# Cross-attention key/value weight staging and value tiles moved into existing pools

A Trainium2 kernel in Tile, reviewed for correctness before it was run.

## The reference

~~~python
import math
import jax, jax.numpy as jnp
from jax import lax
import numpy as np
D_MODEL = 1024
BATCH = 1
SEQ = 512
DEPTH = 1
CHUNK = 64
Q_BLOCK = 128
MEM_LEN = 256
HEAD_DIM = 64
BR_W = 512
N_BRANCH = 4
A_HEADS = BR_W // (2 * HEAD_DIM)
F_HEADS = BR_W // HEAD_DIM
CONV_W = BR_W
CONV_K = 31
SC_W = BR_W
SC_K = 3
IN_COLS = 3 * BR_W + (3 * BR_W + F_HEADS) + 2 * CONV_W + 3 * SC_W
X_HEADS = 4
X_HEAD_DIM = 128
X_W = X_HEADS * X_HEAD_DIM
D_FF = 2816
FFN_K = 3
EPS = 1e-6
kernel_name = "hybrid_parallel_gated_streaming_encoder"
def _rms_norm(x, g):
    xf = x.astype(jnp.float32)
    y = xf * lax.rsqrt(jnp.mean(xf * xf, axis=-1, keepdims=True) + EPS)
    return (y * g.astype(jnp.float32)).astype(x.dtype)
def _layer_norm(x, g, b):
    xf = x.astype(jnp.float32)
    mu = jnp.mean(xf, axis=-1, keepdims=True)
    var = jnp.mean(jnp.square(xf - mu), axis=-1, keepdims=True)
    y = (xf - mu) * lax.rsqrt(var + EPS)
    return (y * g.astype(jnp.float32) + b.astype(jnp.float32)).astype(x.dtype)
def _dwconv_causal(x, w):
    K, C = w.shape
    return lax.conv_general_dilated(x, w[:, None, :].astype(x.dtype), window_strides=(1,),
                                    padding=[(K - 1, 0)], dimension_numbers=('NWC', 'WIO', 'NWC'),
                                    feature_group_count=C)
def _diff_attention(q, k, v, lam, t_pos):
    B, S, H = q.shape[:3]
    nb = S // Q_BLOCK
    scale = HEAD_DIM ** -0.5
    qb = q.reshape(B, nb, Q_BLOCK, H, 2, HEAD_DIM).transpose(1, 0, 2, 3, 4, 5)
    tq = t_pos.reshape(nb, Q_BLOCK)
    k_chunk = t_pos // CHUNK
    def one(args):
        q_blk, tq_blk = args
        s = jnp.einsum('bqhcd,bkhcd->bhcqk', q_blk, k, preferred_element_type=jnp.float32) * scale
        mask = k_chunk[None, :] <= (tq_blk // CHUNK)[:, None]
        p = jax.nn.softmax(jnp.where(mask, s, -jnp.inf), axis=-1)
        a = p[:, :, 0] - lam * p[:, :, 1]
        return jnp.einsum('bhqk,bkhe->bqhe', a.astype(v.dtype), v)
    o = lax.map(one, (qb, tq))
    return o.transpose(1, 0, 2, 3, 4).reshape(B, S, H, 2 * HEAD_DIM)
def _forgetting_attention(q, k, v, log_f, t_pos):
    B, S, H = q.shape[:3]
    nb = S // Q_BLOCK
    scale = HEAD_DIM ** -0.5
    c = jnp.cumsum(log_f.astype(jnp.float32), axis=1)
    c_k = c.transpose(0, 2, 1)
    qb = q.reshape(B, nb, Q_BLOCK, H, HEAD_DIM).transpose(1, 0, 2, 3, 4)
    cb = c.reshape(B, nb, Q_BLOCK, H).transpose(1, 0, 3, 2)
    tq = t_pos.reshape(nb, Q_BLOCK)
    def one(args):
        q_blk, c_blk, tq_blk = args
        s = jnp.einsum('bqhd,bkhd->bhqk', q_blk, k, preferred_element_type=jnp.float32) * scale
        s = s + c_blk[..., None] - c_k[:, :, None, :]
        mask = t_pos[None, :] <= tq_blk[:, None]
        p = jax.nn.softmax(jnp.where(mask, s, -jnp.inf), axis=-1)
        return jnp.einsum('bhqk,bkhd->bqhd', p.astype(v.dtype), v)
    o = lax.map(one, (qb, cb, tq))
    return o.transpose(1, 0, 2, 3, 4).reshape(B, S, H * HEAD_DIM)
def setup_inputs(seed: int = 0) -> dict:
    key = jax.random.key(seed)
    ks = iter(jax.random.split(key, 48))
    L, D = DEPTH, D_MODEL
    def nrm(shape, scale):
        return jax.random.normal(next(ks), shape, jnp.float32) * scale
    def gain(shape):
        return 1.0 + nrm(shape, 0.05)
    return {
        "x": nrm((BATCH, SEQ, D), 1.0),
        "mem": nrm((BATCH, MEM_LEN, D), 1.0),
        "norm_mix_pre": gain((L, D)),
        "norm_mix_post": gain((L, D)),
        "w_in": nrm((L, D, IN_COLS), D ** -0.5),
        "b_fgt": 2.0 + nrm((L, F_HEADS), 0.1),
        "lam_q1": nrm((L, HEAD_DIM), 0.1),
        "lam_k1": nrm((L, HEAD_DIM), 0.1),
        "lam_q2": nrm((L, HEAD_DIM), 0.1),
        "lam_k2": nrm((L, HEAD_DIM), 0.1),
        "diff_norm": gain((L, 2 * HEAD_DIM)),
        "b_glu": nrm((L, 2 * CONV_W), 0.02),
        "conv_dw": nrm((L, CONV_K, CONV_W), CONV_K ** -0.5),
        "conv_dw_b": nrm((L, CONV_W), 0.02),
        "conv_ln_g": gain((L, CONV_W)),
        "conv_ln_b": nrm((L, CONV_W), 0.02),
        "sc_w": nrm((L, SC_K, SC_W), SC_K ** -0.5),
        "w_branch": nrm((L, N_BRANCH, BR_W, D), BR_W ** -0.5),
        "w_gate": nrm((L, D, N_BRANCH * D), D ** -0.5),
        "b_gate": nrm((L, N_BRANCH * D), 0.02),
        "w_out": nrm((L, D, D), D ** -0.5),
        "norm_x_pre": gain((L, D)),
        "norm_x_post": gain((L, D)),
        "norm_mem": gain((L, D)),
        "w_xq": nrm((L, D, X_W), D ** -0.5),
        "w_xkv": nrm((L, D, 2 * X_W), D ** -0.5),
        "w_xo": nrm((L, X_W, D), X_W ** -0.5),
        "norm_ffn_pre": gain((L, D)),
        "norm_ffn_post": gain((L, D)),
        "w_up": nrm((L, D, 2 * D_FF), D ** -0.5),
        "ffn_dw": nrm((L, FFN_K, 2 * D_FF), FFN_K ** -0.5),
        "ffn_dw_b": nrm((L, 2 * D_FF), 0.02),
        "w_down": nrm((L, D_FF, D), D_FF ** -0.5),
    }
def reference(x, mem, norm_mix_pre, norm_mix_post, w_in, b_fgt, lam_q1, lam_k1, lam_q2, lam_k2,
              diff_norm, b_glu, conv_dw, conv_dw_b, conv_ln_g, conv_ln_b, sc_w, w_branch, w_gate,
              b_gate, w_out, norm_x_pre, norm_x_post, norm_mem, w_xq, w_xkv, w_xo, norm_ffn_pre,
              norm_ffn_post, w_up, ffn_dw, ffn_dw_b, w_down):
    B, S, D = x.shape
    t_pos = jnp.arange(S, dtype=jnp.int32)
    sizes = [BR_W, BR_W, BR_W, BR_W, BR_W, BR_W, F_HEADS, 2 * CONV_W, SC_W, SC_W, SC_W]
    cuts = [int(v) for v in np.cumsum(sizes)[:-1]]
    for l in range(DEPTH):
        h = _rms_norm(x, norm_mix_pre[l])
        (a_q, a_k, a_v, f_q, f_k, f_v, f_g, c_u, s_x, s_b, s_c) = jnp.split(h @ w_in[l], cuts, axis=-1)
        lambda_init = 0.8 - 0.6 * math.exp(-0.3 * l)
        lam = (jnp.exp(jnp.sum(lam_q1[l].astype(jnp.float32) * lam_k1[l].astype(jnp.float32)))
               - jnp.exp(jnp.sum(lam_q2[l].astype(jnp.float32) * lam_k2[l].astype(jnp.float32))) + lambda_init)
        ya = _diff_attention(a_q.reshape(B, S, A_HEADS, 2, HEAD_DIM), a_k.reshape(B, S, A_HEADS, 2, HEAD_DIM),
                             a_v.reshape(B, S, A_HEADS, 2 * HEAD_DIM), lam, t_pos)
        ya = (_rms_norm(ya, diff_norm[l]) * (1.0 - lambda_init)).reshape(B, S, BR_W)
        log_f = jax.nn.log_sigmoid(f_g.astype(jnp.float32) + b_fgt[l].astype(jnp.float32))
        yf = _forgetting_attention(f_q.reshape(B, S, F_HEADS, HEAD_DIM), f_k.reshape(B, S, F_HEADS, HEAD_DIM),
                                   f_v.reshape(B, S, F_HEADS, HEAD_DIM), log_f, t_pos)
        c_a, c_g = jnp.split(c_u + b_glu[l], 2, axis=-1)
        yc = _dwconv_causal(c_a * jax.nn.sigmoid(c_g), conv_dw[l]) + conv_dw_b[l]
        yc = jax.nn.silu(_layer_norm(yc, conv_ln_g[l], conv_ln_b[l]))
        ys = s_b * _dwconv_causal(s_c * s_x, sc_w[l])
        br = jnp.stack([ya, yf, yc, ys], axis=2)
        proj = jnp.einsum('bsnc,ncd->bsnd', br, w_branch[l])
        gates = jax.nn.sigmoid(h @ w_gate[l] + b_gate[l]).reshape(B, S, N_BRANCH, D)
        mixed = jnp.sum(gates * proj, axis=2) @ w_out[l]
        x = x + _rms_norm(mixed, norm_mix_post[l])
        hx = _rms_norm(x, norm_x_pre[l])
        m = _rms_norm(mem, norm_mem[l])
        xq = (hx @ w_xq[l]).reshape(B, S, X_HEADS, X_HEAD_DIM)
        xk, xv = jnp.split(m @ w_xkv[l], 2, axis=-1)
        xk = xk.reshape(B, MEM_LEN, X_HEADS, X_HEAD_DIM)
        xv = xv.reshape(B, MEM_LEN, X_HEADS, X_HEAD_DIM)
        sx = jnp.einsum('bqhd,bkhd->bhqk', xq, xk, preferred_element_type=jnp.float32) * (X_HEAD_DIM ** -0.5)
        px = jax.nn.softmax(sx, axis=-1).astype(xv.dtype)
        ox = jnp.einsum('bhqk,bkhd->bqhd', px, xv).reshape(B, S, X_W) @ w_xo[l]
        x = x + _rms_norm(ox, norm_x_post[l])
        hf = _rms_norm(x, norm_ffn_pre[l])
        u = _dwconv_causal(hf @ w_up[l], ffn_dw[l]) + ffn_dw_b[l]
        u_g, u_v = jnp.split(u, 2, axis=-1)
        yff = (jax.nn.silu(u_g) * u_v) @ w_down[l]
        x = x + _rms_norm(yff, norm_ffn_post[l])
    return x
_drawn_inputs = setup_inputs
def setup_inputs(seed=0):
    import zlib
    import numpy as np
    out = dict(_drawn_inputs(seed))
    spreads = {}
    factors = {'b_fgt': 40.664,
     'lam_q1': 200.0,
     'lam_k2': 200.0,
     'b_glu': 7.569,
     'conv_dw_b': 4.499,
     'conv_ln_g': 2.99,
     'conv_ln_b': 8.0,
     'b_gate': 8.0,
     'ffn_dw_b': 4.171,
     'diff_norm': 3.879,
     'lam_k1': 8.0}
    for name, (base, spread) in spreads.items():
        noise = np.random.default_rng([zlib.crc32(name.encode()), seed]).standard_normal(out[name].shape)
        drawn = base * np.exp(spread * noise) if base else spread * noise
        out[name] = __import__('jax').numpy.asarray(drawn.astype(out[name].dtype))
    for name, factor in factors.items():
        out[name] = (out[name] * factor).astype(out[name].dtype)
    return out
~~~

## The kernel before

This version passed the check below.

Parts that the change does not touch are left out, as marked.

~~~python
import math
from contextlib import ExitStack
from types import SimpleNamespace
import concourse.bass as bass
import concourse.tile as tile
from concourse import mybir
from concourse._compat import with_exitstack
F32 = mybir.dt.float32
F32R = mybir.dt.float32r
AF = mybir.ActivationFunctionType
ALU = mybir.AluOpType
AX = mybir.AxisListType
PSUM = bass.MemoryType.PSUM
DRAM = bass.MemoryType.DRAM
P = 128
S = 512
D = 1024
NT = S // P
NK = D // P
BR = 512
HD = 64
MEM = 256
DFF = 2816
NF = DFF // P
EPS = 1e-6
WB = 2 * 520
LINE = 256
HALF_SHIFT = 16
BIG = -float(2.0 ** 100)
LAMBDA_INIT = 0.8 - 0.6 * math.exp(-0.3 * 0)
O_AQ, O_AK, O_AV, O_FQ, O_FK, O_FV, O_FG = 0, 512, 1024, 1536, 2048, 2560, 3072
O_CA, O_CG, O_SX, O_SB, O_SC = 3080, 3592, 4104, 4616, 5128
class Background:
# ... lines 34 to 36 left out
    def add(self, gen, name):
        self.queue.append([name, gen, 0.0])
    def step(self, task):
        try:
# ... lines 41 to 46 left out
    def tick(self):
        self.credit = min(self.credit + (self.clock - self.last) * self.rate, 4.0)
        self.last = self.clock
        for task in list(self.queue[:self.width]):
            while self.credit > 0 and task in self.queue and task[2] <= self.clock:
                self.credit -= self.step(task)
    def drain(self, name):
# ... lines 54 to 57 left out
def hybrid_layer(ctx: ExitStack, tc: tile.TileContext, a: dict, out: bass.AP):
    nc = tc.nc
    V, A, G, PE, SP = nc.vector, nc.scalar, nc.gpsimd, nc.tensor, nc.sync
    gp = ctx.enter_context(tc.tile_pool(name="g", bufs=1))
    psum = ctx.enter_context(tc.tile_pool(name="ps", bufs=4, space=PSUM))
    dram = ctx.enter_context(tc.tile_pool(name="dr", bufs=1, space=DRAM))
    turn_of = SimpleNamespace(n=0, shared=True)
    def bank(tag=None):
        if tag is None:
            turn_of.n += 1
            tag = "av" if turn_of.shared and turn_of.n % 2 else "mm"
        return psum.tile([P, 512], F32, tag=tag, name=f"ps_{tag}", bufs=2)
    def share(shared):
# ... lines 71 to 75 left out
    ident = gp.tile([P, P], F32, name="ident")
# ... lines 77 to 79 left out
    nhalf = gp.tile([P, 8], F32, name="nhalf")
    G.memset(nhalf, -0.5)
    small = {n: gp.tile([P, k], F32, name=n) for n, k in (("lam", 1), ("bfg", 8), ("s_dn", 1))}
    ht_tiles = [gp.tile([P, NK, S], F32R, tag=n, name=n) for n in ("hth", "htl")]
    w_tiles, w_used = {}, {"wh": 0, "wl": 0}
    def space(pool, name, n):
        if n:
            pool.tile([P, n // 4], F32, name=name)
    for i in range(8):
        n = ("wh", "wl")[i % 2]
        w_tiles[n, i // 2] = gp.tile([P, WB], F32R, tag=f"{n}{i // 2}", name=n)
        if i == 0:
            small.update((n, gp.tile([P, k], F32, name=n)) for n, k in (("s_b_gate", 32), ("s_b_glu", 8), ("s_ln_g", 4)))
        elif i < 6:
            n = ("fz_raw", "fz", "fe", "fu", "fd")[i - 1]
            small[n] = gp.tile([P, NT * 8], F32, name=n)
            space(gp, f"gap{i}", -4 * WB % LINE - 128)
        elif i == 6:
            space(gp, f"gap{i}", -4 * WB % LINE)
    small.update((n, gp.tile([P, k], F32, name=n)) for n, k in (("cq", NT * 8), ("s_ln_b", 4)))
    space(gp, "gap7", 160)
    def weights_tile(kind):
        i = w_used[kind]
        w_used[kind] += 1
        return w_tiles.pop((kind, i), None) or gp.tile([P, WB], F32R, tag=f"{kind}{i % 4}", name=kind)
# ... lines 105 to 109 left out
            A.activation(hi, ps, AF.Copy if isinstance(scale, float) else AF.Identity, scale=scale)
            V.scalar_tensor_tensor(lo, ps, scale, hi.bitcast(F32), ALU.mult, ALU.subtract)
    def same(ins):
        return ins
    def load_raw(src, shape, order=same, more=False):
        n = int(math.prod(shape[1:]))
        if more and ns.xr:
            raw = ns.xr.tile([P, D], F32, tag="xr", name="xr", bufs=4)
        else:
            raw = gp.tile([P, WB], F32, tag="wr", name="wr", bufs=2)
        t = raw[:, :n]
        order(SP.dma_start(t.rearrange("p (k c) -> p k c", k=shape[1]) if len(shape) == 3 else t, src))
        return raw, shape
    def split_weights(raw, shape, low=V, order=same, shift=0):
        n = int(math.prod(shape[1:]))
        hi, lo = weights_tile("wh"), weights_tile("wl")
# ... lines 126 to 129 left out
        hi, lo = hi[:, shift:shift + n], lo[:, shift:shift + n]
        order(A.copy(hi, raw[:, :n]))
        low.tensor_tensor(lo, raw[:, :n], hi.bitcast(F32), ALU.subtract)
        return view(hi), view(lo)
    def load_weights(src, shape, low=V, order=same, shift=0, more=False):
        return split_weights(*load_raw(src, shape, more=more), low, order, shift)
    def cols(w, c0, n=P, k0=0, nk=NK):
        return w[k0 * P:(k0 + nk) * P, c0:c0 + n].rearrange("(k p) c -> p k c", p=P), [P, nk, n]
    bg = Background(0.7, 2)
    def run_blocks(jobs, ahead=3):
        jobs = iter(jobs)
        pending = []
        def fetch():
            while True:
                job = next(jobs, None)
                if job is None:
                    return
                if job[1] is None:
                    pending.append((job[0]() if callable(job[0]) else job[0] or (), job[2]))
                else:
                    pending.append((load_weights(*job[:2], *job[3:]), job[2]))
                if job[0] is not None:
                    return
        for _ in range(ahead):
            fetch()
        while pending:
            if pending[0][0]:
                fetch()
            w, body = pending.pop(0)
            body(*w)
            bg.tick()
# ... lines 161 to 166 left out
    def mm3(ps, w_hi, w_lo, x_hi, x_lo, first, last):
        matmul(ps, w_hi, x_hi, first, False)
        matmul(ps, w_hi, x_lo, False, False)
        matmul(ps, w_lo, x_hi, False, last)
    def channel_major(ps, w, act, sl=slice(0, S)):
        hi, lo = w
# ... lines 173 to 177 left out
    def by_pass(ps, w, act, sl):
        hi, lo = w
        nk = hi.shape[1]
        for h in range(2):
            ks = range(h * nk // 2, (h + 1) * nk // 2)
            for i, (w_p, x_p) in enumerate(((hi, act[0]), (lo, act[0]), (hi, act[1]))):
                for k in ks:
                    matmul(ps[:, sl], w_p[:, k, :], x_p[:, k, sl], i == k == 0, i == 2 and k == nk - 1)
    def rstd_of(pool, parts, n=1):
        m = pool.tile([P, n], F32, tag="st_m", name="st_m", bufs=4)
        r = pool.tile([P, n], F32, tag="st_r", name="st_r", bufs=4)
# ... lines 189 to 194 left out
    def normed(pool, x_t, gain, y_t):
        ms = pool.tile([P, 1], F32, tag="st_s", name="st_s", bufs=4)
# ... lines 197 to 210 left out
    def new_ht():
        if ht_tiles:
            return ht_tiles.pop(0), ht_tiles.pop(0)
        return (gp.tile([P, NK, S], F32R, tag="hth", name="hth"),
                gp.tile([P, NK, S], F32R, tag="htl", name="htl"))
    ht = new_ht()
    tc.swap_default_side()
    m1 = tc.tile_pool(name="m1", bufs=1)
    m1p = m1.__enter__()
    tc.swap_default_side()
    m2 = tc.tile_pool(name="m2", bufs=1)
    m2p = m2.__enter__()
    m2b = tc.tile_pool(name="m2b", bufs=1)
    m2bp = m2b.__enter__()
    def e4(dtype=F32):
        return m1p.tile([P, 2, S], dtype, tag="e", name="e", bufs=3)
# ... lines 227 to 231 left out
    gain_src = m2bp.tile([1, D], F32, tag="y8b", name="gain_src", bufs=2)
    keep(A.dma_start(gain_src, a["norm_mix_pre"]))
    gain_row = m1p.tile([P, D], F32, tag="pth", name="gain_row", bufs=2)
    keep(G.memset(gain_row[:, 512:], 0.0))
    ones = m1p.tile([P, P], F32, tag="fbias", name="ones", bufs=2)
# ... lines 237 to 240 left out
    keep(V.tensor_copy(gain_row[0:1], gain_src))
    space(m1p, "gap10", 64)
    xs = m1p.tile([P, NT, D], F32, tag="v", name="xs")
    space(m1p, "gap11", LINE - 64)
    for t in range(2):
        keep(SP.dma_start(xs[:, t], x_d[t * P:(t + 1) * P, :]))
    raw_a = [e4() for _ in range(2)]
    mask_a = gp.tile([P, S], F32, name="mask_a")
# ... lines 249 to 267 left out
    ]
    where, rows, par = {}, [], []
    for i, plan in enumerate(plans):
        r_t = m1p.tile([P, P], F32, tag="fbias" if i == 2 else "ck", name=f"rows{i}", bufs=2)
        n = 0
        for name, src, cnt in plan:
            tc.keep_in_program_order(SP.dma_start(r_t[n:n + cnt, :], src))
            where[name] = (i, n)
            n += cnt
        rows.append((r_t, n))
    gain = [bank("sc"), bank("sc")]
    glu = [bank("mm") for _ in range(2)]
    def busy(n):
        keep(PE.matmul(glu[0][:, :n], ones, rest[:, 0, :n], start=True, stop=True))
    for _ in range(3):
        busy(256)
    for i in range(2):
        keep(PE.matmul(gain[i], ones, gain_row[:, i * 512:(i + 1) * 512], start=True, stop=True))
    y01, r01, parts01 = [], [], []
    for t in range(2):
        y_t = m1p.tile([P, D], F32, tag="ptl", name="nt", bufs=2)
        parts = [m1p.tile([P, 1], F32, tag=f"st_s{i}", name=f"st_s{i}", bufs=2) for i in range(2)]
        keep(A.activation(y_t[:, :512], xs[:, t, :512], AF.Square, scale=1.0 / math.sqrt(D), accum_out=parts[0]))
        keep(V.tensor_tensor_reduce(y_t[:, 512:], xs[:, t, 512:], xs[:, t, 512:], scale=1.0 / D, scalar=0.0,
                                    op0=ALU.mult, op1=ALU.add, accum_out=parts[1]))
        y01.append(y_t)
        parts01.append(parts)
    for _ in range(3):
        busy(256)
    for t in range(2):
        r01.append(rstd_of(m1p, parts01[t]))
    wa = [m1p.tile([P, 6 * S], F32R, tag="qk", name="wa", bufs=2)[:, HALF_SHIFT:HALF_SHIFT + 4 * S].rearrange(
        "p (a b) -> p a b", a=4) for _ in range(2)]
    space(m1p, "gap12", 32)
    w_a = [(blocks4(w[:, 0:2]), blocks4(w[:, 2:4])) for w in wa]
    def high_a(i, h):
# ... lines 304 to 360 left out
    for i in range(2):
        for p in range(3):
            first_half(i, p, w_g[i], glu[2:])
            if p == 2 - 2 * i:
                with tc.issue_after(casts[-1].ins):
                    y_t = normed(m1p, xs[:, 2 + i], gain, m1p.tile([P, D], F32, tag="ptl", name="nt", bufs=2))
# ... lines 367 to 370 left out
    def to_columns():
        for i, (r_t, n) in enumerate(rows):
            ps = bank("tr")
            transpose(ps[:, :n], r_t[:n, :], n)
            t = gp.tile([P, P], F32, name=f"par{i}")
# ... lines 376 to 390 left out
    class Sums:
        def __init__(self, w, pairs, tile, queue, name):
            self.w, self.tile, self.queue, self.held = w, tile, queue, {}
            self.pairs, self.dram = pairs, dram.tile([pairs * P, 2 * D], F32, name=name)
        def load(self, q):
            if q < self.pairs:
                self.held[q] = [self.tile() for _ in range(2)]
# ... lines 398 to 408 left out
        def parts(self, phase, job, q):
            rows = [slice((2 * q + i) * P, (2 * q + i + 1) * P) for i in range(2)]
            t2, t1, n4, t3 = (self.dram[q * P:(q + 1) * P, i * S:(i + 1) * S] for i in range(4))
            return {(0, 0): (self.w[rows[0], :S], t2), (0, 1): (t1, t3), (1, 0): (self.w[rows[1], :],),
                    (1, 1): (n4,)}[phase, job]
    def load_parts(raw, parts):
        c = 0
        for x in parts:
# ... lines 417 to 423 left out
    SEVEN = {(0, 0): (("M1", 0), ("M6", 1)), (0, 1): (("M5", 2), ("M7", 3)),
# ... lines 425 to 429 left out
    def y8(dtype=F32R):
        return m2p.tile([P, 4, S], dtype, tag="y8", name="y8", bufs=2)
    def y8b():
        return m2bp.tile([P, 4, S], F32R, tag="y8b", name="y8b", bufs=2)
    acc = [m2p.tile([P, S], F32, tag=f"acc{m}", name=f"acc{m}") for m in range(NK)]
# ... lines 435 to 497 left out
    def conv_norm_task():
        xn = m1p.tile([P, 5, S], F32, tag="qk", name="xn", bufs=2)
        yield 0.0, 2.0
        for t in range(NT):
# ... lines 502 to 504 left out
            st = m1p.tile([P, 6], F32, tag="bn6", name="bn6", bufs=2)
            mv = m1p.tile([P, 2], F32, tag="bn2", name="bn2", bufs=2)
# ... lines 507 to 550 left out
    def v_jobs(c0, dst):
        st = {}
        for kb in range(4):
            def body(hi, lo, kb=kb):
                if kb == 0:
                    st["ps"] = [bank() for _ in range(NT)]
                if kb == 3:
                    v = m1p.tile([P, 2, NT, BR], F32R, tag="v", name="v")
# ... lines 559 to 568 left out
    def qk_jobs(cq, ck, j, then):
        st = {}
        rows = (slice(0, HD), slice(HD, P))
        def body_q(hi, lo):
            qk = st["qk"] = m1p.tile([P, 6, S], F32R, tag="qk", name="qk", bufs=2)
# ... lines 574 to 609 left out
    def pt_tiles():
        return (m1p.tile([P, 4, 256], F32R, tag="pth", name="pth", bufs=2),
                m1p.tile([P, 4, 256], F32R, tag="ptl", name="ptl", bufs=2))
    def a_task(h, qk, v):
        es, pt, av = {}, None, None
        for step in range(6):
# ... lines 616 to 626 left out
            if step < 4:
                qt, w = step, (step + 1) * P
                e = es[qt] = e4()
                st = m1p.tile([P, 8], F32, tag="st8", name="st8", bufs=4)
# ... lines 631 to 654 left out
        ms = m1p.tile([P, NT], F32, tag="ms4", name="ms4", bufs=2)
# ... lines 656 to 668 left out
    crows = dram.tile([8, S], F32, name="crows")
    cq = small["cq"].rearrange("p (t h) -> p t h", t=NT)
    def vf_jobs(dst):
# ... lines 672 to 687 left out
        for kb in range(4):
            def body(hi, lo, kb=kb):
                held.append((hi, lo))
                if kb == 0:
                    dst.append(m1p.tile([P, NT, 8, 2, HD], F32R, tag="v", name="v"))
# ... lines 693 to 738 left out
    def f_task(p, qk, v):
# ... lines 740 to 743 left out
        for j in range(2):
            t = m1p.tile([P, S], F32, tag="ck", name="ck", bufs=2)
            G.dma_start(t, crows[2 * p + j:2 * p + j + 1, :].rearrange("a s -> (a s)").partition_broadcast(P))
            ck.append(t)
        yield 0.0, 2.0
        es, pts, av = {}, None, None
        for step in range(6):
            if step in (3, 5):
                if av is None:
                    av = [bank("av"), bank("av")]
                for j in range(2):
                    hl = v[0][:, :, 2 * p + j]
                    values(av[j], lambda kt: ((hl[:, kt], 0), (hl[:, kt], 1)), pts[j], step // 2 - 1)
            while step == 1 and f_steps[p - 1] < 6:
                yield 0.0, 0.5
            f_steps[p] = step + 1
            cost = 0.0
            if 1 <= step <= 4:
                if step in (1, 3):
                    pts = [pt_tiles() for _ in range(2)]
                e = es.pop(step - 1)
                for j in range(2):
                    to_keys_major(e[:, j], step, pts[j][0], pts[j][1], (step - 1) % 2)
                cost += 0.1 + 0.3 * step
            if step < 4:
                qt, w = step, (step + 1) * P
                e = es[qt] = e4()
                st = m1p.tile([P, 8], F32, tag="st8", name="st8", bufs=4)
                for j in range(2):
                    head = 2 * p + j
                    bias = m1p.tile([P, S], F32, tag="fbias", name="fbias", bufs=2)
# ... lines 775 to 791 left out
            yield cost, 4.5
        if "f" not in y:
            y["f"] = (y8(), y8())
        e = e4()
# ... lines 796 to 801 left out
    def gate_blocks(n, key, dst=lambda m: acc[m], last=None):
        for m0 in range(0, NK, 2):
            st = {}
            def body_g(hi, lo, m, st=st):
                ps = bank()
                channel_major(ps, (hi, lo), ht)
                e = m2p.tile([P, S], F32, tag="ge", name="ge", bufs=2)
                A.activation(e, ps, AF.Tanh, bias=half["gate"][:, n * 8 + m:n * 8 + m + 1], scale=0.5)
                st[m] = e
            def body_b(hi, lo, m0=m0, st=st):
                for i in range(2):
# ... lines 813 to 819 left out
                    else:
                        V.scalar_tensor_tensor(e, e, 1.0, ps, ALU.add, ALU.mult)
                        V.tensor_tensor(dst(m), acc[m], e, ALU.add)
                    if last is not None:
                        last(m)
            for i in range(2):
# ... lines 826 to 828 left out
    ns = SimpleNamespace()
    def then(f):
        return None, None, f
    def kv_blocks(p):
        return qk_jobs(O_FQ, O_FK, p, lambda qk: bg.add(f_task(p, qk, vf), "f"))
    def mixer_jobs():
        yield from c_jobs()
        yield then(lambda: bg.add(lam_task(), "lam"))
        yield from d_jobs()
        yield then(lambda: bg.add(conv_norm_task(), "conv"))
        wide = m1p.tile([P, NT, D], F32, tag="v", name="wide")
        free = iter([wide[:, i] for i in (0, 1, 2, 3) * 2])
        ns.out_sums = out_sums = Sums(w_out, NK // 2, lambda: next(free), SP, "out_sums")
        steps = {5: (out_sums.load, 0), 6: (out_sums.load, 1), 9: (out_sums.add, 0), 10: (out_sums.store, 0),
                 11: (out_sums.add, 1)}
        for i, job in enumerate(gate_blocks(3, "d")):
            yield job
            if i in steps:
                yield then(lambda f=steps[i]: f[0](f[1]))
        yield then(lambda: y.pop("d"))
        vj = v_jobs(O_AV, va)
        yield then(lambda: (out_sums.store(1), out_sums.load(2), out_sums.load(3)) and None)
        for f, q in ((out_sums.add, 2), (out_sums.add, 3)):
            yield next(vj)
            yield then(lambda f=f, q=q: f(q))
            yield then(lambda q=q: out_sums.store(q))
        yield from vj
        yield share(False)
        gc = gate_blocks(2, "c")
        for h, n in enumerate((0, 2, 4, 6)):
            yield from qk_jobs(O_AQ, O_AK, h, lambda qk, h=h: bg.add(a_task(h, qk, va), "a"))
            if n:
                yield then(lambda: bg.drain("conv"))
            for _ in range(n):
                yield next(gc)
        yield then(lambda: bg.drain("a"))
        yield from vf_jobs(vf)
        yield from kv_blocks(0)
        ga = gate_blocks(0, "a")
        for p in range(1, 4):
            yield from kv_blocks(p)
            for _ in range(4):
                yield next(ga)
        yield then(lambda: bg.drain("f"))
    def new_pool(name, right):
        if right:
            tc.swap_default_side()
        pool = tc.tile_pool(name=name, bufs=1, reuse_waits="tile")
# ... lines 877 to 879 left out
        return pool, handle
    def close(pool):
        pool.__exit__(None, None, None)
    def stage(tag, name):
        return ns.xm.tile([P, D], F32, tag=tag, name=name)
    def open_last_branch():
        close(m1)
        close(m2b)
        ns.xm_, ns.xm = new_pool("xm", True)
        ns.mt = (ns.xm.tile([P, NK, MEM], F32R, tag="mth", name="mth"),
                 ns.xm.tile([P, NK, MEM], F32R, tag="mtl", name="mtl"))
        ns.kx = (ns.xm.tile([P, 4, MEM], F32R, name="kxh"), ns.xm.tile([P, 4, MEM], F32R, name="kxl"))
        space(ns.xm, "gap8", 96)
        ns.gain = stage("s0", "g_mem")
        G.dma_start(ns.gain, a["norm_mem"][0].partition_broadcast(P))
        bg.add(mem_task(), "mem")
        ns.mix_, ns.mixp = new_pool("mix", True)
        ns.mix, ns.mix_parts, ns.wide = {}, {}, None
        qa = [mix_tile("qa0", 4)]
        hl = [[mix_tile(f"m{i}{q}", 4, F32R) for i in range(2)] for q in range(NK // 2)]
        qa.append(mix_tile("qa1", 4))
        ns.mix_a, ns.mix_b, ns.mix_hl = qa, [mix_tile(f"qb{q}", 3) for q in range(NK // 2)], hl
    def mix_tile(tag, n, dtype=F32):
        return ns.mixp.tile([P, n, S // 2], dtype, tag=tag, name="mix")
    def mix_place(m):
        if m % 2 == 0:
            q = m // 2
            ns.mix[q] = (ns.mix_a.pop(0) if ns.mix_a else mix_tile(f"qa{q % 2}", 4)), ns.mix_b[q]
        return ns.mix[m // 2][m % 2][:, 0:2].rearrange("p a b -> p (a b)")
    def mix_done(m):
        if m % 2:
            activation_sums(*ns.mix[m // 2], V)
            mix_split(0, m // 2)
    def mix_split(phase, q):
        x = ns.mix[q][phase]
        n = x.shape[1]
        hi, lo = (t[:, :n] for t in ([mix_tile(f"m{i}{q}", 4, F32R) for i in range(2)] if phase else ns.mix_hl[q]))
        split(x, hi, lo, 0.5)
        ns.mix_parts[phase, q] = hi, lo
    def mem_task():
        for t in range(2):
            m_t = stage("s1", "m_t")
            G.dma_start(m_t, mem_d[t * P:(t + 1) * P, :])
            y_t = normed(ns.xm, m_t, [ns.gain], stage("s2", "mn"))
            yield 1.3, 8.0
            to_channels(y_t, ns.mt, t)
            yield 1.2, 0.0
    def kx_jobs():
        for h in range(4):
            def body(hi, lo, h=h):
                ps = bank()
                channel_major(ps, (hi, lo), ns.mt, slice(0, MEM))
                split(ps[:, :MEM], ns.kx[0][:, h], ns.kx[1][:, h])
            yield *cols(w_xkv, h * P), body, V, same, HALF_SHIFT, True
    def vx_jobs():
        st = {}
        for kb in range(4):
            def body(hi, lo, kb=kb):
                if kb == 0:
                    st["ps"] = [bank() for _ in range(2)]
                for t in range(2):
                    sl = slice(t * P, (t + 1) * P)
                    for k in range(2):
                        kk = kb * 2 + k
                        mm3(st["ps"][t], ns.mt[0][:, kk, sl], ns.mt[1][:, kk, sl], hi[:, k], lo[:, k],
                            kk == 0, kk == NK - 1)
                    if kb == 3:
                        split(st["ps"][t], ns.vx[0][:, t], ns.vx[1][:, t])
            yield *cols(w_xkv, BR, BR, kb * 2, 2), body, V, same, 0, True
    def last_branch_jobs():
        yield then(open_last_branch)
        gf = gate_blocks(1, "f", mix_place, mix_done)
        yield next(gf)
        yield next(gf)
        yield share(True)
        yield from gf
    def half_norm(ps, gain, dst, i):
        sl = slice(i * 512, (i + 1) * 512)
        ms = ns.work.tile([P, 1], F32, tag=f"pm{i}", name=f"pm{i}", bufs=4)
        junk = ns.work.tile([P, 512], F32, tag="junk", name="junk", bufs=2)
# ... lines 960 to 962 left out
    def norm_task(t, ms, scaled, src, gain, act):
        V.scalar_tensor_tensor(ns.out[t], scaled, rstd_of(ns.work, ms), src, ALU.mult, ALU.add)
        if act is ns.hx:
            load_x(t + 2)
        y_t = normed(ns.work, ns.out[t], [gain], ns.work.tile([P, D], F32, tag="nt", name="nt", bufs=2))
# ... lines 968 to 970 left out
    def load_x(t):
        if t < NT:
            ns.x[t] = ns.work.tile([P, D], F32, tag="xin", name="xin", bufs=2)
            G.dma_start(ns.x[t], x_d[t * P:(t + 1) * P, :])
    def open_mix_out():
        close(m2)
        ns.res_, resp = new_pool("res", False)
        ns.xr = None
        ns.out = [resp.tile([P, D], F32, name=f"res{t}") for t in range(NT)]
        ns.work_, ns.work = new_pool("work", False)
        ns.mix_u = ns.work.tile([P, 2, S], F32, name="mix_u")
        ns.wide = gp.tile([P, NK // 2, D], F32, tag="hth", name="wide")
        ns.post, ns.pre = stage("s0", "g_post"), stage("s1", "g_pre")
        G.dma_start(ns.post, a["norm_mix_post"][0].partition_broadcast(P))
        G.dma_start(ns.pre, a["norm_x_pre"][0].partition_broadcast(P))
        ns.x = {}
        load_x(0)
        load_x(1)
    def mix_out_jobs():
        pairs = NK // 2
        jobs = [(0, q, job) for q in range(pairs) for job in range(2)]
        for q in range(0, pairs, 2):
# ... lines 993 to 995 left out
        def load(n):
            while len(raws) < min(n, len(jobs)):
                phase, q, job = jobs[len(raws)]
                if ns.wide is None:
                    raw = gp.tile([P, WB], F32, tag="wr", name="wr", bufs=2)[:, :D]
                else:
                    raw = ns.wide[:, len(raws) % 4]
                parts = ns.out_sums.parts(phase, job, q)
                load_parts(raw, parts + ns.out_sums.parts(phase, job, q + 1) if len(parts) == 1 and job else parts)
                raws.append(raw)
        def weights(n):
            phase, q, job = jobs[n]
            load(n + 1 if ns.wide is None else n + 3)
            if phase and not job:
                mix_split(1, q)
            hi, lo = weights_tile("wh")[:, :D], weights_tile("wl")[:, :D]
# ... lines 1012 to 1026 left out
        def square(t, i, x):
            ms[t, i] = ns.work.tile([P, 1], F32, tag=f"pm{i}", name=f"pm{i}", bufs=4)
            junk = ns.work.tile([P, 512], F32, tag="junk", name="junk", bufs=2)
            A.activation(junk, x, AF.Square, scale=1.0 / math.sqrt(D), accum_out=ms[t, i])
            V.tensor_tensor(place(t, i), x, ns.post[:, cuts[i]], ALU.mult)
        def middle(job):
            u = ns.mix_u
            if job == 0:
                ns.m1 = stage("s2", "m1").rearrange("p (t c) -> p t c", t=2)
                for t in range(2):
                    A.copy(ns.m1[:, t], banks["M1"][t])
# ... lines 1038 to 1040 left out
            ns.z7, z = (ns.mixp.tile([P, 2, S], F32, tag=f"qa{i}", name="z") for i in range(2))
# ... lines 1042 to 1047 left out
        def ends():
            for name, t, token, i, x in (("M2", 0, 0, 0, ns.m1), ("M3", 0, 0, 1, ns.mix_u), ("M2", 1, 1, 0, ns.m1),
                                         ("M3", 1, 1, 1, ns.mix_u), ("M4", 0, 2, 0, ns.z7), ("M4", 1, 3, 0, ns.z7)):
                for n, ws in held:
                    products(n, ws, name, (t,))
# ... lines 1053 to 1060 left out
        def body(n, ws):
# ... lines 1062 to 1064 left out
            if n >= len(jobs) - 3:
                held.append((n, ws))
                if n == len(jobs) - 1:
                    ends()
                return
            products(n, ws)
            if (phase, q) == (0, pairs - 1):
                middle(job)
        for n in range(len(jobs)):
            yield (lambda n: lambda: weights(n))(n), None, (lambda n: lambda ws: body(n, ws))(n)
    xscale = float(P) ** -0.5
    def close_mix():
        close(ns.mix_)
        ns.vxp_, vxp = new_pool("vxp", False)
        ns.vx = (vxp.tile([P, 2, BR], F32R, name="vxh"), vxp.tile([P, 2, BR], F32R, name="vxl"))
        ns.xr_, ns.xr = new_pool("xr", True)
    def open_cross():
        close(ns.xr_)
        ns.xp_, ns.xp = new_pool("xp", True)
        ns.xq = (ns.xp.tile([P, 4, S], F32R, name="xqh"), ns.xp.tile([P, 4, S], F32R, name="xql"))
        ns.pt = {}
        ns.xp_gap = True
    def cross_task(h, half):
        ps = bank("sc")
        for i in range(2):
            q = slice((2 * half + i) * P, (2 * half + i + 1) * P)
            mm3(ps[:, i * MEM:(i + 1) * MEM], ns.xq[0][:, h, q], ns.xq[1][:, h, q], ns.kx[0][:, h],
                ns.kx[1][:, h], True, True)
        p2 = ps.rearrange("p (i k) -> p i k", i=2)
        st = ns.xp.tile([P, 8], F32, tag="st8", name="st8", bufs=4)
        e = ns.xp.tile([P, 2, MEM], F32, tag="xe", name="xe", bufs=5)
# ... lines 1096 to 1103 left out
        yield 1.4, 6.0
        while half == 1 and (h, 0) in ns.pt:
            yield 0.0, 0.5
        ps = bank("tr")
# ... lines 1108 to 1110 left out
        pt = tuple(ns.xp.tile([P, 2, 2 * P], F32R, tag=n, name=n, bufs=4) for n in ("pth", "ptl"))
        split(ps.rearrange("p (k c) -> p k c", k=2), pt[0], pt[1])
        ns.pt[h, half] = pt
        if ns.xp_gap:
            ns.xp_gap = space(ns.xp, "gap9", 64)
        yield 0.6, 0.0
    def xq_jobs():
        held = []
        for h in range(4):
            def body(hi, lo, h=h):
                held.append((hi, lo))
                def part(h, half):
                    sl = slice(half * 256, (half + 1) * 256)
# ... lines 1124 to 1136 left out
    def cross_values(half):
        bg.drain(f"x{half}")
        for j in range(2):
            ps = bank()
            for i in range(2):
                h = 2 * j + i
                pt = ns.pt.pop((h, half))
                for kt in range(2):
                    vsl = slice(h * P, (h + 1) * P)
                    mm3(ps[:, i * 256:(i + 1) * 256], ns.vx[0][:, kt, vsl], ns.vx[1][:, kt, vsl],
                        pt[0][:, kt], pt[1][:, kt], kt == 0, kt == 1)
            sl = slice(half * 256, (half + 1) * 256)
# ... lines 1149 to 1151 left out
    def open_cross_out():
        ns.ox = (ns.xm.tile([P, 4, S], F32R, tag="mth", name="oxh"),
                 ns.xm.tile([P, 4, S], F32R, tag="mtl", name="oxl"))
# ... lines 1155 to 1158 left out
    def cross_out_jobs():
        held = []
        for b in range(4):
            def body(hi, lo, b=b):
                held.append((hi, lo))
                if b < 3:
                    return
                for t in range(NT):
# ... lines 1167 to 1169 left out
                    ms, o = [], ns.work.tile([P, D], F32, tag="xin", name="o", bufs=2)
                    for half in range(2):
                        ps = bank()
                        for k in range(4):
                            wh, wl = held[half * 2 + k // 2]
                            mm3(ps, ns.ox[0][:, k, sl], ns.ox[1][:, k, sl], wh[:, k % 2], wl[:, k % 2],
                                k == 0, k == 3)
                        ms.append(half_norm(ps, ns.post, o, half))
                        bg.tick()
                    bg.add(norm_task(t, ms, o, ns.out[t], ns.pre, ns.hf), f"n{t // 2}")
                    bg.tick()
            yield *cols(w_xo, b // 2 * 512, 512, b % 2 * 2, 2), body
    def open_ffn():
        bg.drain("n1")
        close(ns.vxp_)
        close(ns.work_)
        close(ns.xp_)
        close(ns.xm_)
        ns.fp_, ns.fp = new_pool("ffn", False)
        ns.work = ns.fp
        ns.quart = [(ns.fp.tile([P, 4, S // 2], F32, tag=f"qa{q}", name="qa"),
                     ns.fp.tile([P, 3, S // 2], F32, tag=f"qb{q}", name="qb")) for q in range(NF // 2)]
        ns.post = ns.fp.tile([P, D], F32, name="g_ffn")
        G.dma_start(ns.post, a["norm_ffn_post"][0].partition_broadcast(P))
    def up_jobs():
        st, held = {}, []
        def done(j, i, ps):
            if i == 0:
                st[j] = ns.fp.tile([P, 2, S], F32, tag="c", name="c", bufs=2)
# ... lines 1199 to 1201 left out
            if i == 1:
                th = ns.fp.tile([P, S], F32, tag="th", name="th")
# ... lines 1204 to 1210 left out
        for n in range(2 * NF):
            def body(hi, lo, n=n):
# ... lines 1213 to 1225 left out
                (channel_major if n else by_pass)(ps, (hi, lo), ns.hf, slice(0, S // 2))
                held.append((j, i, ps, (hi, lo)))
                if n == 3:
                    open_ffn()
# ... lines 1230 to 1232 left out
                    ns.sums = Sums(w_down, NF // 2, lambda: ns.fp.tile([P, D], F32, tag="dw", name="wp", bufs=4), A,
# ... lines 1234 to 1237 left out
    def down_jobs():
# ... lines 1239 to 1241 left out
        def load(n):
            while len(raws) < min(n, 2 * len(order)):
                (phase, q), job = order[len(raws) // 2], len(raws) % 2
                raw = ns.fp.tile([P, D], F32, tag="dw", name="dw", bufs=4)
                load_parts(raw, ns.sums.parts(phase, job, q))
                raws.append(raw)
        def split_to(hi, lo, x):
            A.copy(hi, x)
            V.tensor_tensor(lo, x, hi.bitcast(F32), ALU.subtract)
        def activations(phase, q):
            if (phase, q) == (0, 0):
                hi, lo = (gp.tile([P, WB], F32R, tag="wr", name="wr", bufs=2) for _ in range(2))
            elif (phase, q) == (1, pairs - 1):
                hi, lo = (ns.fp.tile([P, D], F32R, tag=f"qa{i}", name="a3") for i in range(2))
            else:
                if "slots" not in parts:
                    parts["slots"] = [t[:, i * 4:i * 4 + 4].rearrange("p a b -> p (a b)") for t in new_ht()
                                      for i in range(2)]
# ... lines 1260 to 1266 left out
        def weights(phase, q, job):
            n = 2 * (phase * pairs + q) + job
            load(n + 3)
            if job == 0:
                activations(phase, q)
            raw = raws[n]
            if (phase, job) == (1, 1):
                both = ns.fp.tile([P, D], F32R, tag=f"qa{q}", name="n4")
                both = both[:, :half], both[:, half:]
                split_to(*both, raw[:, :half])
                return [both],
            if (phase, q) == (1, pairs - 1):
                hi, lo = (ns.fp.tile([P, D], F32R, tag="dw", name="dwr", bufs=4) for _ in range(2))
            else:
                hi, lo = weights_tile("wh")[:, :D], weights_tile("wl")[:, :D]
            split_to(hi, lo, raw)
            return [(hi[:, i * half:(i + 1) * half], lo[:, i * half:(i + 1) * half]) for i in range(2)],
        def step(name, t, q, a, w, phase, cut=slice(0, S)):
# ... lines 1285 to 1287 left out
        def pair_tile(tag):
            return ns.fp.tile([P, 2, S], F32, tag=tag, name="o", bufs=2)
        def square(x, i, pieces=1):
            n, ms = S // pieces, []
            for c in range(pieces):
                ms.append(ns.fp.tile([P, 1], F32, tag=f"pm{i}", name=f"pm{i}", bufs=4))
                A.activation(ns.fp.tile([P, S], F32, tag="th", name="junk")[:, :n], x[:, c * n:(c + 1) * n], AF.Square,
# ... lines 1295 to 1298 left out
        def middle(job):
            if job == 0:
                m1 = gp.tile([P, WB], F32, tag="wr", name="wr", bufs=2)
# ... lines 1302 to 1309 left out
            z7 = parts["z7"] = ns.fp.tile([P, 2, S], F32, name="z7")
# ... lines 1311 to 1337 left out
        def ends():
# ... lines 1339 to 1348 left out
            spare = [ns.fp.tile([P, D], F32, tag="dw", name="o", bufs=4) for _ in range(2)]
            spare.append(gp.tile([P, WB], F32, tag="wr", name="wr", bufs=2)[:, :D])
            waiting = None
            with tc.manual_schedule(engines={e.engine for e in (PE, V, A, G)}):
                for name, t, i, x in (("M4", 0, 0, z7), ("M4", 1, 0, z7), ("M2", 0, 0, m1), ("M3", 0, 1, u),
# ... lines 1354 to 1358 left out
                    if waiting:
                        finish(*waiting)
                        waiting = None
                    if r is not None:
                        other = z[:, t] if name == "M4" else spare[t][:, gains[0]]
                        waiting = token, {1 - i: other, i: o}, r
                finish(*waiting)
        def body(phase, q, job, ws):
            if (q, job) == (0, 0):
                banks.update(seven_banks(phase))
            if phase and q >= pairs - hold:
                held.append((q, job, ws))
                if (q, job) == (pairs - 1, 1):
                    ends()
# ... lines 1373 to 1382 left out
    def all_jobs():
        yield from mixer_jobs()
        yield from last_branch_jobs()
        yield then(lambda: bg.drain("mem"))
        yield then(open_mix_out)
        yield from mix_out_jobs()
        yield then(close_mix)
        yield from kx_jobs()
        yield from vx_jobs()
        yield then(open_cross)
        yield from xq_jobs()
        yield then(open_cross_out)
        yield from cross_out_jobs()
        yield from up_jobs()
        yield from down_jobs()
    run_blocks(all_jobs())
    close(ns.fp_)
    close(ns.res_)
_INS = ['x', 'mem', 'norm_mix_pre', 'norm_mix_post', 'w_in', 'b_fgt', 'lam_q1', 'lam_k1', 'lam_q2', 'lam_k2',
        'diff_norm', 'b_glu', 'conv_dw', 'conv_dw_b', 'conv_ln_g', 'conv_ln_b', 'sc_w', 'w_branch', 'w_gate',
        'b_gate', 'w_out', 'norm_x_pre', 'norm_x_post', 'norm_mem', 'w_xq', 'w_xkv', 'w_xo', 'norm_ffn_pre',
        'norm_ffn_post', 'w_up', 'ffn_dw', 'ffn_dw_b', 'w_down']
def kernel(**inputs):
# ... lines 1406 to 1409 left out
    from concourse.bass_utils import run_bass_kernel_spmd as _run
    nc = _bacc.Bacc("TRN2", target_bir_lowering=False, num_devices=1)
    arrays, args = {}, {}
    for name in _INS:
        v = _np.ascontiguousarray(inputs[name])
        arrays[f"in_{name}"] = v
        args[name] = nc.dram_tensor(f"in_{name}", v.shape, _mybir.dt.from_np(v.dtype), kind="ExternalInput").ap()
    out = nc.dram_tensor("out_0", (1, S, D), _mybir.dt.float32, kind="ExternalOutput").ap()
    with _tile.TileContext(nc, schedule_with_timeline_sim=True) as tc:
        hybrid_layer(tc, args, out[0])
    r = _run(nc, [arrays], core_ids=[0])
    return r.results[0]["out_0"]
~~~

## The change

The change removes two SBUF pools opened between the mixer output projection and cross-attention. Raw key/value weights are now staged in four 1024-float buffers that the mixer-output pool no longer needs: three rows of a merged `qb` tile and the `qa1` slot. The cross-attention value pair goes into the slots of `mix_u` and `s2`, which are dead by then. The mixer pool therefore stays open until `open_cross`, and the first key/value loads can be prefetched without using the `wr` slots.

~~~diff
--- before.py
+++ after.py
@@ -112,10 +112,14 @@
     def same(ins):
         return ins
     def load_raw(src, shape, order=same, more=False):
         n = int(math.prod(shape[1:]))
-        if more and ns.xr:
-            raw = ns.xr.tile([P, D], F32, tag="xr", name="xr", bufs=4)
+        if more:
+            if not ns.xr:
+                rows = mix_tile("qb", 12).rearrange("p (i a) b -> p i (a b)", i=3)
+                ns.xr = [rows[:, i] for i in range(3)] + [mix_tile("qa1", 4).rearrange("p a b -> p (a b)")]
+            raw = ns.xr.pop(0)
+            ns.xr.append(raw)
         else:
             raw = gp.tile([P, WB], F32, tag="wr", name="wr", bufs=2)
         t = raw[:, :n]
         order(SP.dma_start(t.rearrange("p (k c) -> p k c", k=shape[1]) if len(shape) == 3 else t, src))
@@ -888,24 +892,23 @@
         ns.xm_, ns.xm = new_pool("xm", True)
         ns.mt = (ns.xm.tile([P, NK, MEM], F32R, tag="mth", name="mth"),
                  ns.xm.tile([P, NK, MEM], F32R, tag="mtl", name="mtl"))
         ns.kx = (ns.xm.tile([P, 4, MEM], F32R, name="kxh"), ns.xm.tile([P, 4, MEM], F32R, name="kxl"))
-        space(ns.xm, "gap8", 96)
         ns.gain = stage("s0", "g_mem")
         G.dma_start(ns.gain, a["norm_mem"][0].partition_broadcast(P))
         bg.add(mem_task(), "mem")
         ns.mix_, ns.mixp = new_pool("mix", True)
         ns.mix, ns.mix_parts, ns.wide = {}, {}, None
         qa = [mix_tile("qa0", 4)]
         hl = [[mix_tile(f"m{i}{q}", 4, F32R) for i in range(2)] for q in range(NK // 2)]
         qa.append(mix_tile("qa1", 4))
-        ns.mix_a, ns.mix_b, ns.mix_hl = qa, [mix_tile(f"qb{q}", 3) for q in range(NK // 2)], hl
+        ns.mix_a, ns.mix_b, ns.mix_hl = qa, mix_tile("qb", 12), hl
     def mix_tile(tag, n, dtype=F32):
         return ns.mixp.tile([P, n, S // 2], dtype, tag=tag, name="mix")
     def mix_place(m):
         if m % 2 == 0:
             q = m // 2
-            ns.mix[q] = (ns.mix_a.pop(0) if ns.mix_a else mix_tile(f"qa{q % 2}", 4)), ns.mix_b[q]
+            ns.mix[q] = (ns.mix_a.pop(0) if ns.mix_a else mix_tile(f"qa{q % 2}", 4)), ns.mix_b[:, 3 * q:3 * q + 3]
         return ns.mix[m // 2][m % 2][:, 0:2].rearrange("p a b -> p (a b)")
     def mix_done(m):
         if m % 2:
             activation_sums(*ns.mix[m // 2], V)
@@ -920,8 +923,10 @@
         for t in range(2):
             m_t = stage("s1", "m_t")
             G.dma_start(m_t, mem_d[t * P:(t + 1) * P, :])
             y_t = normed(ns.xm, m_t, [ns.gain], stage("s2", "mn"))
+            if t == 0:
+                space(ns.xm, "gap8", 96)
             yield 1.3, 8.0
             to_channels(y_t, ns.mt, t)
             yield 1.2, 0.0
     def kx_jobs():
@@ -943,8 +948,11 @@
                         kk = kb * 2 + k
                         mm3(st["ps"][t], ns.mt[0][:, kk, sl], ns.mt[1][:, kk, sl], hi[:, k], lo[:, k],
                             kk == 0, kk == NK - 1)
                     if kb == 3:
+                        if t == 0:
+                            ns.vx = (ns.work.tile([P, 2, BR], F32R, tag="mix_u", name="vxh"),
+                                     ns.xm.tile([P, 2, BR], F32R, tag="s2", name="vxl"))
                         split(st["ps"][t], ns.vx[0][:, t], ns.vx[1][:, t])
             yield *cols(w_xkv, BR, BR, kb * 2, 2), body, V, same, 0, True
     def last_branch_jobs():
         yield then(open_last_branch)
@@ -977,9 +985,9 @@
         ns.res_, resp = new_pool("res", False)
         ns.xr = None
         ns.out = [resp.tile([P, D], F32, name=f"res{t}") for t in range(NT)]
         ns.work_, ns.work = new_pool("work", False)
-        ns.mix_u = ns.work.tile([P, 2, S], F32, name="mix_u")
+        ns.mix_u = ns.work.tile([P, 2, S], F32, tag="mix_u", name="mix_u")
         ns.wide = gp.tile([P, NK // 2, D], F32, tag="hth", name="wide")
         ns.post, ns.pre = stage("s0", "g_post"), stage("s1", "g_pre")
         G.dma_start(ns.post, a["norm_mix_post"][0].partition_broadcast(P))
         G.dma_start(ns.pre, a["norm_x_pre"][0].partition_broadcast(P))
@@ -1072,15 +1080,10 @@
                 middle(job)
         for n in range(len(jobs)):
             yield (lambda n: lambda: weights(n))(n), None, (lambda n: lambda ws: body(n, ws))(n)
     xscale = float(P) ** -0.5
-    def close_mix():
+    def open_cross():
         close(ns.mix_)
-        ns.vxp_, vxp = new_pool("vxp", False)
-        ns.vx = (vxp.tile([P, 2, BR], F32R, name="vxh"), vxp.tile([P, 2, BR], F32R, name="vxl"))
-        ns.xr_, ns.xr = new_pool("xr", True)
-    def open_cross():
-        close(ns.xr_)
         ns.xp_, ns.xp = new_pool("xp", True)
         ns.xq = (ns.xp.tile([P, 4, S], F32R, name="xqh"), ns.xp.tile([P, 4, S], F32R, name="xql"))
         ns.pt = {}
         ns.xp_gap = True
@@ -1180,9 +1183,8 @@
                     bg.tick()
             yield *cols(w_xo, b // 2 * 512, 512, b % 2 * 2, 2), body
     def open_ffn():
         bg.drain("n1")
-        close(ns.vxp_)
         close(ns.work_)
         close(ns.xp_)
         close(ns.xm_)
         ns.fp_, ns.fp = new_pool("ffn", False)
@@ -1385,9 +1387,8 @@
         yield from last_branch_jobs()
         yield then(lambda: bg.drain("mem"))
         yield then(open_mix_out)
         yield from mix_out_jobs()
-        yield then(close_mix)
         yield from kx_jobs()
         yield from vx_jobs()
         yield then(open_cross)
         yield from xq_jobs()
~~~

## The check

The check is the build for the chip, then a run in the instruction-level simulator with its race detector on. The run must end, and the outputs must be finite and agree with the reference within bounds. The ways it can end:

A. it passes
B. a data race: two accesses to the same memory (SBUF, PSUM or DRAM) that nothing orders, a PSUM bank conflict among them
C. a semaphore race: a wait that different increments can meet, or an increment or clear that is not ordered with a wait and can change what the wait sees
D. deadlock or hang: instructions wait on each other for ever, whether the build finds the cycle, the simulator stops, or the run times out
E. NaN or inf turns up in an output or on the way
F. wrong values: finite, but they differ from the reference by more than the check allows
G. a read of memory that was never written or still holds another tile's data, or an access out of bounds
H. the build refuses the kernel: no space, an operand or instruction that the hardware rules do not allow, or a check of the builder such as low-precision accumulation
I. the chip stops the program with an error

## The review, before the run

The main risk is early reuse. `run_blocks` fetches three jobs ahead, so the first `load_raw(..., more=True)` is traced before the last three mixer-output bodies. Any old `qb` or `qa1` access traced after that point would be one the new tile has to wait for, and could close a cycle.

**`qb`.** The old tile is written through `mix_place` and `activation_sums`. It is last read in `mix_split(1, q)`, as `ns.mix[q][1]`. That call sits in `weights(n)`, which runs at fetch time (`if phase and not job: mix_split(1, q)`). Every mixer-output `weights(n)` is fetched before the first key job, so all old readers precede the new tile. The SP DMA into row 0 waits for their release. Those splits need only phase-0 products on PE, so there is no cycle.

**`qa1`.** The holders in order are q=1, q=3, then `z` in `middle`, then the staging buffer. `z` is a local, while the tile that `ends()` needs is kept as `ns.z7` in `qa0`, which the change never reuses. `middle` runs with the last phase-0 job, before the first key fetch. Its final lines are hidden. The deferred `norm_task` needs a contiguous `[P, D]` operand, and the old code closed the mixer pool straight after `ends()`. Neither fits results left in `z`.

**Staging views.** `mix_tile("qb", 12)` is 12 × 256 floats. Rearranged with `i=3` it gives three rows of 1024, and `qa1` gives a fourth. Key blocks need 8 × 128 = 1024 floats and value blocks 2 × 512 = 1024, so each load fills its row completely. Eight loads cycle four buffers twice. Each second DMA is ordered after the `A.copy` and `low.tensor_tensor` that read the same slice. The staging dtype is F32, so the DMA from SP does no cast.

**`ns.xr`.** `open_mix_out` sets it to `None` long before the first key fetch. The list is never empty afterwards, because of `pop(0)` then `append`. Any `more` load after `open_cross` would already have hit a closed pool in the old version, since the fourth query fetch comes after that close.

**`vxh` in `mix_u`.** Size is 2 × 512 × 4 = 4 KiB on both sides. `ns.mix_u` is last read in `ends()`, in the final mixer-output body. The new tile is created in the kb=3 value body at `t == 0`, and both halves are split from PSUM there.

**`vxl` in `s2`.** The earlier holders are the two `mn` tiles (drained by `bg.drain("mem")`) and `ns.m1`, also last read in `ends()`. A later `stage("s2", ...)` before `cross_values` would block. The visible later consumers need only `ns.post` and `ns.pre`, which use `s0` and `s1`.

**Merged `mix_b`.** `ns.mix_b[:, 3 * q:3 * q + 3]` covers 0..11 for q = 0..3. `x.shape[1]` is still 3 in `mix_split`, and `[:, 0:2]` still flattens to 512.

**Pool order.** On the right, `xm` then `mix`; `mix` closes and `xp` opens above `xm`. On the left, `res` then `work`. `open_ffn` closes `work`, `xp`, `xm`, which is a valid stack order. The value tiles live in `work` and `xm`, both open until after `cross_values`. Slots and pools taken over wait for the old tile's accessors.

**Space.** Four 3 KiB tiles become one 12 KiB tile. `gap8` only moves within `xm`. The cross phase loses the 8 KiB value pool and the 16 KiB staging pool; `mix` now stays open until `open_cross`, but beside the same pools as during the mixer output, so the overall peak does not grow.

**PSUM and numerics.** Bank use and matmul flags are untouched. Value tiles stay F32R and are still written by `split`, so results should be unchanged.

The place that deserves least trust is the `qa1`/`qb` reuse ahead of the last three mixer-output bodies, because parts of `middle`, `place` and `ends` are not shown.

Chances: A 88%, B 2%, C 1%, D 3%, E 1%, F 1%, G 2%, H 2%, I 0%.

Forecast: A

## The result

The version passed the check.

## An earlier try

An earlier version of this change deadlocked:

~~~text
DeadlockException: Deadlock detected!
Tile ps_mm_6249 (needed by I-6250, InstMatmult from kernel.py::166) is waiting for a slot of tag 'mm' of pool 'ps' (bufs=2); all of that tag's slots are held by ps_mm_6065, ps_mm_6163.
Tile wr_6190 (needed by I-6191, InstDMACopy from kernel.py::125) is waiting for a slot of tag 'wr' (without tag= or offset=, a tile's tag is its name) of pool 'g' (bufs=2); all of that tag's slots are held by wr_6108, wr_6157.
Tile wh_6110 (needed by I-6112, InstTensorCopy from kernel.py::135) is waiting for a slot of tag 'wh0' of pool 'g' (bufs=1); all of that tag's slots are held by wh_5995.
Tile wh_6159 (needed by I-6161, InstTensorCopy from kernel.py::135) is waiting for a slot of tag 'wh1' of pool 'g' (bufs=1); all of that tag's slots are held by wh_6013.
Tile ps_av_6285 (needed by I-6286, InstMatmult from kernel.py::166) is waiting for a slot of tag 'av' of pool 'ps' (bufs=2); all of that tag's slots are held by ps_av_6114, ps_av_6196.
If the tiles on a line above must be live at the same time, raise bufs= for their tag or give some of them another tag.
  line 1417, in kernel: with _tile.TileContext(nc, schedule_with_timeline_sim=True) as tc:
~~~

From that version to this one:

~~~diff
--- before.py
+++ after.py
@@ -887,19 +887,18 @@
     def stage(tag, name):
         return ns.xm.tile([P, D], F32, tag=tag, name=name)
     def open_last_branch():
         close(m1)
         close(m2b)
         ns.xm_, ns.xm = new_pool("xm", True)
         ns.mt = (ns.xm.tile([P, NK, MEM], F32R, tag="mth", name="mth"),
                  ns.xm.tile([P, NK, MEM], F32R, tag="mtl", name="mtl"))
         ns.kx = (ns.xm.tile([P, 4, MEM], F32R, name="kxh"), ns.xm.tile([P, 4, MEM], F32R, name="kxl"))
-        space(ns.xm, "gap8", 96)
         ns.gain = stage("s0", "g_mem")
         G.dma_start(ns.gain, a["norm_mem"][0].partition_broadcast(P))
         bg.add(mem_task(), "mem")
         ns.mix_, ns.mixp = new_pool("mix", True)
         ns.mix, ns.mix_parts, ns.wide = {}, {}, None
         qa = [mix_tile("qa0", 4)]
         hl = [[mix_tile(f"m{i}{q}", 4, F32R) for i in range(2)] for q in range(NK // 2)]
         qa.append(mix_tile("qa1", 4))
         ns.mix_a, ns.mix_b, ns.mix_hl = qa, mix_tile("qb", 12), hl
@@ -919,18 +918,20 @@
         n = x.shape[1]
         hi, lo = (t[:, :n] for t in ([mix_tile(f"m{i}{q}", 4, F32R) for i in range(2)] if phase else ns.mix_hl[q]))
         split(x, hi, lo, 0.5)
         ns.mix_parts[phase, q] = hi, lo
     def mem_task():
         for t in range(2):
             m_t = stage("s1", "m_t")
             G.dma_start(m_t, mem_d[t * P:(t + 1) * P, :])
             y_t = normed(ns.xm, m_t, [ns.gain], stage("s2", "mn"))
+            if t == 0:
+                space(ns.xm, "gap8", 96)
             yield 1.3, 8.0
             to_channels(y_t, ns.mt, t)
             yield 1.2, 0.0
     def kx_jobs():
         for h in range(4):
             def body(hi, lo, h=h):
                 ps = bank()
                 channel_major(ps, (hi, lo), ns.mt, slice(0, MEM))
                 split(ps[:, :MEM], ns.kx[0][:, h], ns.kx[1][:, h])
@@ -943,19 +944,20 @@
                     st["ps"] = [bank() for _ in range(2)]
                 for t in range(2):
                     sl = slice(t * P, (t + 1) * P)
                     for k in range(2):
                         kk = kb * 2 + k
                         mm3(st["ps"][t], ns.mt[0][:, kk, sl], ns.mt[1][:, kk, sl], hi[:, k], lo[:, k],
                             kk == 0, kk == NK - 1)
                     if kb == 3:
                         if t == 0:
-                            ns.vx = [mix_tile(f"m{i}0", 4, F32R).rearrange("p (t a) b -> p t (a b)", t=2) for i in range(2)]
+                            ns.vx = (ns.work.tile([P, 2, BR], F32R, tag="mix_u", name="vxh"),
+                                     ns.xm.tile([P, 2, BR], F32R, tag="s2", name="vxl"))
                         split(st["ps"][t], ns.vx[0][:, t], ns.vx[1][:, t])
             yield *cols(w_xkv, BR, BR, kb * 2, 2), body, V, same, 0, True
     def last_branch_jobs():
         yield then(open_last_branch)
         gf = gate_blocks(1, "f", mix_place, mix_done)
         yield next(gf)
         yield next(gf)
         yield share(True)
         yield from gf
@@ -978,19 +980,19 @@
         if t < NT:
             ns.x[t] = ns.work.tile([P, D], F32, tag="xin", name="xin", bufs=2)
             G.dma_start(ns.x[t], x_d[t * P:(t + 1) * P, :])
     def open_mix_out():
         close(m2)
         ns.res_, resp = new_pool("res", False)
         ns.xr = None
         ns.out = [resp.tile([P, D], F32, name=f"res{t}") for t in range(NT)]
         ns.work_, ns.work = new_pool("work", False)
-        ns.mix_u = ns.work.tile([P, 2, S], F32, name="mix_u")
+        ns.mix_u = ns.work.tile([P, 2, S], F32, tag="mix_u", name="mix_u")
         ns.wide = gp.tile([P, NK // 2, D], F32, tag="hth", name="wide")
         ns.post, ns.pre = stage("s0", "g_post"), stage("s1", "g_pre")
         G.dma_start(ns.post, a["norm_mix_post"][0].partition_broadcast(P))
         G.dma_start(ns.pre, a["norm_x_pre"][0].partition_broadcast(P))
         ns.x = {}
         load_x(0)
         load_x(1)
     def mix_out_jobs():
         pairs = NK // 2
~~~

## Which parts matter

Each of these was run through the same check:

- the change without its part at lines 116 to 117 (from `if more and ns.xr:`) of the kernel before: passed the check
- the change without its part at lines 907 to 924 (from `ns.mix[q] = (ns.mix_a.pop(0) if ns.mix_a else mix_tile(f"qa{q % 2}", 4`) of the kernel before: was refused by the build ("ValueError: Input dims and shape must have the same length. input_dims = [["p"], ["a"], ["b"]], input_shape = [12, 2] /   line 1397, in hybrid_layer: run_blocks(all_jobs()) /   line 163, in run_blocks: body(*w)")

## Why

The riskiest choice is where the value pair lives, and the earlier try bears on it. That try took `ns.vx` from `mix_tile(f"m{i}0", 4, F32R)`, in the `mix` pool. `open_cross` begins with `close(ns.mix_)` and then opens `xp` on the same side. The only visible reader, `cross_values`, pops `ns.pt`. That dictionary is created in `open_cross` and filled by `cross_task` from tiles of `xp`. So in code order the values were read after their pool was closed and `xp` was opened on the same side.

The sizes fit a cycle. In `mix`, `qa0` takes 4 KiB, followed by `m00` and `m10` at 4 KiB each. In `xp`, `xqh` and `xql` take 8 KiB each. If both pools are laid out in creation order from the same base, `xqh` covers `m00` and `xql` covers `m10`. The pools carry `reuse_waits="tile"`, so writing `ns.xq` would wait for the release of `ns.vx`. That release needs `cross_values`, which needs `ns.pt`, which needs scores computed from `ns.xq`.

The deadlock message prints the pile-up, not this root. In it every holder was created before its waiter: `wr_6190` waits for `wr_6108` and `wr_6157`, `wh_6110` waits for `wh_5995`, and `ps_mm_6249` waits for `ps_mm_6065` and `ps_mm_6163`. Four PSUM banks are held, two per tag. That agrees with evacuations that cannot write their targets, but the last link is inferred.

The passing version takes `vxh` from `ns.work` (tag `mix_u`) and `vxl` from `ns.xm` (tag `s2`). Both pools stay open until `open_ffn`. The previous holders, `ns.mix_u` and `ns.m1`, are last visibly read in `ends()`, in the last mixer-output body. That body comes before the value body that creates the new tiles, so on the printed code the slots are released by earlier work. Both slots are 4 KiB and so are both tiles.

The staging buffers are reused early, because `run_blocks` fetches three jobs ahead. The first `more=True` load is traced while the last three mixer-output bodies are still pending. For `qb` the last visible read, `mix_split(1, q)`, sits in `weights(n)`. That runs at fetch, and every mixer-output fetch precedes the first key fetch. The last visible holder of `qa1` is the local `z` from `middle`, while `ends()` reads `ns.z7`, which is in `qa0`. Had the `qb` reads been in `body(n, ws)`, those in the last three bodies would have come after the new tile was requested (not run).

With the `load_raw` part left out, `ns.xr` stays `None` and the loads use `wr`. That version passed, so the value placement does not depend on the new staging. That the staging itself is safe rests on the full version's pass.

The merged `qb` needs the column slice `ns.mix_b[:, 3 * q:3 * q + 3]`. With that part left out, `ns.mix_b[q]` indexes partitions, and the build refused the result with `input_shape = [12, 2]`.

The evidence leaves another thing open. `gap8` moved between the earlier try and this version, together with `ns.vx`, and no run separates the two. The run without lines 907 to 924 also drops the new `gap8` line, but it stops at the shape error first.

## On a chip

The pass covers the build's ordering, the race detector and the values in the simulator; it does not show whether staging outside the `wr` slots saves any time on a chip. The code leaves matmul flags and bank use as they were in the version before, and no chip run is shown for either version.

## The review in hindsight

The forecast of A was right. The deciding step was under pool order: "The value tiles live in `work` and `xm`, both open until after `cross_values`." That lifetime is what the earlier try lacked, since its values lived in `mix`, which `open_cross` closes before they are read. The fetch-time reading of `mix_split(1, q)` was also the right way to close the `qb` question.

The review placed least trust in the `qa1`/`qb` reuse. The failure shown is of the earlier try and points at its value tiles instead; it does not bear on that doubt. For `qa1` it leaned partly on how the old code closed the pool, because the end of `middle` is not printed; the pass supports that conclusion.

The review treated the `gap8` move as harmless, and the runs neither contradict nor isolate that.

## What to carry to other kernels

When a tile moves into a slot of an existing pool, find its last reader in code order and check that the pool is still open there. If the pool closes earlier, list which new tiles take its bytes and whether that last reader depends on them. When loads are fetched ahead, order old reads and new tiles by when they are traced, at fetch or in the body. When several tiles become one, recheck every index: one that picked a tile may now pick partitions, as the refused build showed.
